# A change to a kernel

A Trainium2 kernel in Tile. Each change is traced through the code before it is run; then its result is given, and at the end why.

## The inputs

From the reference program:

~~~python
D_MODEL = 1024
BATCH = 1
SEQ = 256
DEPTH = 1
CHUNK = 64
N_HEADS_A = 4
HEAD_DIM_A = 64
WIDTH_A = N_HEADS_A * 2 * HEAD_DIM_A
Q_BLOCK = 128
N_HEADS_B = 8
HEAD_DIM_B = 64
WIDTH_B = N_HEADS_B * HEAD_DIM_B
N_PREV_CHUNKS = 8
REL_CLIP = 128
IN_COLS = 3 * WIDTH_A + 3 * WIDTH_B + 2 * D_MODEL
N_EXPERTS = 32
TOP_K = 4
D_FF = 1024
SWIGLU_ALPHA = 1.702
SWIGLU_LIMIT = 7.0
EXPERT_BLOCK = 128
DEEPNORM_ALPHA = (2 * DEPTH) ** 0.25
DEEPNORM_BETA = (8 * DEPTH) ** -0.25
LN_EPS = 1e-5
kernel_name = "hybrid_diffattn_chunkband_moe_deepnorm"
_drawn_inputs = setup_inputs
def setup_inputs(seed: int = 0) -> dict:
    key = jax.random.key(seed)
    ks = jax.random.split(key, 24)
    L, D, E, F = DEPTH, D_MODEL, N_EXPERTS, D_FF
    nrm = lambda k, shape: jax.random.normal(k, shape, jnp.float32)
    col_scale = np.ones((IN_COLS,), np.float32)
    col_scale[2 * WIDTH_A:3 * WIDTH_A] = DEEPNORM_BETA
    col_scale[3 * WIDTH_A + 2 * WIDTH_B:3 * WIDTH_A + 3 * WIDTH_B] = DEEPNORM_BETA
    return {
        "x": nrm(ks[0], (BATCH, SEQ, D)),
        "ln_in_g": 1.0 + 0.05 * nrm(ks[1], (D,)),
        "ln_in_b": 0.02 * nrm(ks[2], (D,)),
        "w_in": nrm(ks[3], (L, D, IN_COLS)) * (D ** -0.5) * jnp.asarray(col_scale),
        "b_gate": 0.02 * nrm(ks[4], (L, 2 * D)),
        "lambda_q1": 0.1 * nrm(ks[5], (L, HEAD_DIM_A)),
        "lambda_k1": 0.1 * nrm(ks[6], (L, HEAD_DIM_A)),
        "lambda_q2": 0.1 * nrm(ks[7], (L, HEAD_DIM_A)),
        "lambda_k2": 0.1 * nrm(ks[8], (L, HEAD_DIM_A)),
        "subln_w": 1.0 + 0.05 * nrm(ks[9], (L, 2 * HEAD_DIM_A)),
        "rel_bias": 0.1 * nrm(ks[10], (L, N_HEADS_B, 2 * REL_CLIP + 1)),
        "w_branch_a": nrm(ks[11], (L, WIDTH_A, D)) * (WIDTH_A ** -0.5) * DEEPNORM_BETA,
        "w_branch_b": nrm(ks[12], (L, WIDTH_B, D)) * (WIDTH_B ** -0.5) * DEEPNORM_BETA,
        "w_out": nrm(ks[13], (L, D, D)) * (D ** -0.5) * DEEPNORM_BETA,
        "ln1_g": 1.0 + 0.05 * nrm(ks[14], (L, D)),
        "ln1_b": 0.02 * nrm(ks[15], (L, D)),
        "w_router": nrm(ks[16], (L, D, E)) * (D ** -0.5),
        "b_router": 0.01 * nrm(ks[17], (L, E)),
        "w_exp_in": nrm(ks[18], (L, E, D, 2 * F)) * (D ** -0.5) * DEEPNORM_BETA,
        "b_exp_in": 0.01 * nrm(ks[19], (L, E, 2 * F)),
        "w_exp_out": nrm(ks[20], (L, E, F, D)) * (F ** -0.5) * DEEPNORM_BETA,
        "b_exp_out": 0.01 * nrm(ks[21], (L, E, D)),
        "ln2_g": 1.0 + 0.05 * nrm(ks[22], (L, D)),
        "ln2_b": 0.02 * nrm(ks[23], (L, D)),
    }
def setup_inputs(seed=0):
    import zlib
    import numpy as np
    out = dict(_drawn_inputs(seed))
    spreads = {}
    factors = {'b_gate': 8.0,
     'lambda_q1': 200.0,
     'lambda_k1': 4.376,
     'lambda_q2': 5.276,
     'lambda_k2': 7.898,
     'subln_w': 5.985,
     'rel_bias': 8.0,
     'w_branch_b': 3.266,
     'b_router': 21.388,
     'b_exp_in': 26.34,
     'b_exp_out': 8.0,
     'ln2_b': 2.913}
    for name, (base, spread) in spreads.items():
        noise = np.random.default_rng([zlib.crc32(name.encode()), seed]).standard_normal(out[name].shape)
        drawn = base * np.exp(spread * noise) if base else spread * noise
        out[name] = __import__('jax').numpy.asarray(drawn.astype(out[name].dtype))
    for name, factor in factors.items():
        out[name] = (out[name] * factor).astype(out[name].dtype)
    return out
~~~

## The kernel

This version passes the check below. Parts that the changes do not touch are left out, as marked.

~~~python
import math
from contextlib import ExitStack
import concourse.bass as bass
import concourse.tile as tile
from concourse import mybir
from concourse.masks import make_identity
from concourse._compat import with_exitstack
F32 = mybir.dt.float32
F32R = mybir.dt.float32r
BF16 = mybir.dt.bfloat16
I32 = mybir.dt.int32
AF = mybir.ActivationFunctionType
ALU = mybir.AluOpType
AX = mybir.AxisListType
ET = mybir.EngineType
PSUM = bass.MemoryType.PSUM
DRAM = bass.MemoryType.DRAM
P = 128
D = 1024
S = 256
NT = S // P
KC = D // P
# ... lines 23 to 25 left out
NE = 32
FF = 1024
CAP = 64
HALF_CAP = 32
N_FIXED = 2
# ... lines 31 to 33 left out
ALPHA = 2.0 ** 0.25
# ... lines 35 to 39 left out
def kernel_body(
    ctx: ExitStack,
# ... lines 42 to 46 left out
):
    nc = tc.nc
    V, A, G, T = nc.vector, nc.scalar, nc.gpsimd, nc.tensor
    const = ctx.enter_context(tc.tile_pool(name="const", bufs=1))
    ring_a = ctx.enter_context(tc.tile_pool(name="ring_a", bufs=5))
# ... lines 52 to 57 stand in the diff
    ps = ctx.enter_context(tc.tile_pool(name="ps", bufs=1, space=PSUM))
    n_bank = dict.fromkeys(("sc", "po", "mm", "tr"), 0)
    def bank(shape, name, tag):
        n_bank[tag] += 1
        return ps.tile(shape, F32, name=name, tag=f"{tag}{n_bank[tag] % 2}")
    def wslot(pool, name):
        return pool.tile([P, 4096], F32, name=name, tag="w")
    n_turn = [0]
    def turn_by_turn(shape, name):
        n_turn[0] += 1
        return keep.tile(shape, F32, name=name, tag=f"f{n_turn[0] % 4}")
# ... lines 69 to 78 stand in the diff
        if i % 2:
            A.copy(dst, src)
            return None
        return V.tensor_copy(dst, src)
    pows = []
    def rsqrt_eps(pool, var, shape, name):
        ve = pool.tile(shape, F32, name=f"{name}_ve", tag="rs_ve", bufs=2)
        V.tensor_scalar(ve, var, LN_EPS, None, op0=ALU.add)
        r = pool.tile(shape, F32, name=f"{name}_r", tag="rs_r", bufs=2)
        pows.append(G.tensor_tensor(r, ve, nhalf[:, :shape[1]], op=ALU.pow))
        return r
    def ln_stats(halves, name, done=0):
        st = const.tile([P, 2, 6], F32, name=f"{name}_st", tag="ln_st", bufs=2)
        for j in range(2):
            V.bn_stats(st[:, j, :], halves[j])
        mv = const.tile([P, 2], F32, name=f"{name}_mv", tag="ln_mv", bufs=2)
        V.bn_aggr(mv, st)
        return mv[:, 0:1], rsqrt_eps(const, mv[:, 1:2], [P, 1], name)
    def ln_apply(halves, mu, r, g, b, dst):
        for j in range(2):
            c = slice(j * 512, (j + 1) * 512)
            V.scalar_tensor_tensor(dst[:, c], halves[j], mu, g[j], op0=ALU.subtract, op1=ALU.mult)
        for j in range(2):
            c = slice(j * 512, (j + 1) * 512)
            last = V.scalar_tensor_tensor(dst[:, c], dst[:, c], r, b[j], op0=ALU.mult, op1=ALU.add)
        return last
    def two(ap):
        return [ap[:, j * 512:(j + 1) * 512] for j in range(2)]
    def split(hi, lo, src):
        A.copy(hi, src)
        return V.tensor_tensor(lo, src, hi, op=ALU.subtract)
    W_TAGS = (late, ("w_hi", 4), ("w_lo", 4))
    A_TAGS = (heads, ("oaT0", 1), ("oaT1", 1))
    B_TAGS = (heads, ("obT0", 1), ("obT1", 1))
    F_TAGS = (keep, ("f0", 1), ("f1", 1))
    def split_w(src, name, tags=W_TAGS, eng=V):
        got = []
        n = src.shape[1]
        step = n // 2 if tags is W_TAGS else n
        for k in range(0, n, step):
            part = src[:, k:k + step, :]
            hi, lo = [tags[0].tile(list(part.shape), F32R, name=f"{name}_{k}_{i}", tag=t, bufs=bufs)
                      for i, (t, bufs) in enumerate(tags[1:])]
            A.copy(hi, part)
            (eng[k // step % len(eng)] if isinstance(eng, tuple) else eng).tensor_tensor(lo, part, hi, op=ALU.subtract)
            got += [(hi[:, i, :], lo[:, i, :]) for i in range(step)]
        return got
    def mm3(dst, a, b, first, last):
        T.matmul(dst, a[0], b[0], start=first, stop=False)
        T.matmul(dst, a[0], b[1], start=False, stop=False)
        return T.matmul(dst, a[1], b[0], start=False, stop=last)
    ident = const.tile([P, P], F32, name="ident")
    nhalf = const.tile([P, 8], F32, name="nhalf")
    ones_row = early.tile([1, P], F32, name="ones_row")
    hr = [[keep.tile([P, 512], F32, name=f"hr{t}{j}", tag=f"t{2 * t + j}") for j in range(2)] for t in range(NT)]
    va = early.tile([P, NT, 512], F32, name="va")
    def stay_warm(n, tag="tr1"):
        pw = ps.tile([P, P], F32, name="warm", tag=tag)
        for _ in range(n):
            T.matmul(pw, ident, ident, start=True, stop=True)
# ... lines 139 to 150 stand in the diff
    wr = early.tile([P, KC, NE], F32, name="wr")
    br = early.tile([1, NE], F32, name="br")
    few = early.tile([16, 2 * P], F32, name="few")
    be_f = early.tile([P, 512], F32, name="be_f", tag="be_f")
    nc.sync.dma_start(rb, rel_bias[0])
# ... lines 156 to 162 left out
    nc.sync.dma_start(few[4:8, :], ln1_b[0].rearrange("(i c) -> i c", i=4))
    nc.sync.dma_start(be_f, b_exp_in[0].rearrange("e (a c) -> (e a) c", c=512))
    w_ka = load_w_in(1)
    make_identity(nc, ident)
    V.memset(nhalf, -0.5)
# ... lines 168 to 183 stand in the diff
        c = slice(j * 512, (j + 1) * 512)
        V.scalar_tensor_tensor(hr[t][j], xt[t][:, c], stats[t][0], gb[0][j], op0=ALU.subtract, op1=ALU.mult)
    def finish(t, j):
        V.scalar_tensor_tensor(hr[t][j], hr[t][j], stats[t][1], gb[1][j], op0=ALU.mult, op1=ALU.add)
    def turn(t, kk):
        pt = bank([P, 4, P], f"ht{t}_{kk}", "tr")
        for j in range(4):
            T.transpose(pt[:, j, :], hr[t][kk][:, j * P:(j + 1) * P], ident)
        hi, lo_ = [h[:, kk * 4:kk * 4 + 4, t * P:(t + 1) * P] for h in hT]
        A.copy(hi, pt)
        return lambda: V.tensor_tensor(lo_, pt, hi, op=ALU.subtract)
    pm_va = [bank([P, 512], f"pR2_{t}", "mm") for t in range(NT)]
    ws = {}
    def rows_part(t, k2):
        for a, b in ((0, 0), (1, 0), (0, 1)):
            for k in range(k2, k2 + 2):
                T.matmul(pm_va[t], hT[a][:, k, t * P:(t + 1) * P], ws[k2][k % 2][b],
# ... lines 201 to 228 stand in the diff
    ka = early.tile([P, HA, S], F32, name="ka")
    def first_split(u):
        w, c = ((w_qa, 0), (w_ka, 1))[u // 4]
        return split_w(w[:, :, u % 4 * P:(u % 4 + 1) * P], f"w{c}_{u % 4}", (A_TAGS, B_TAGS, W_TAGS, W_TAGS)[u % 4])
    def first_mm(u, ws):
        if u % 2 == 0:
            pm_first.append(bank([P, 2, S], f"pT{u // 4}_{u}", "mm"))
        for k in range(KC):
            mm3(pm_first[-1][:, u % 2, :], ws[k], [h[:, k, :] for h in hT], k == 0, k == KC - 1)
        if u % 2:
# ... lines 239 to 245 stand in the diff
        evac(t, va[:, t, :], pm_va[t])
    for u in range(4):
# ... lines 248 to 255 stand in the diff
    rows = const.tile([P, 2, NE], F32, name="rows")
    ext = early.tile([HB, 384], F32, name="ext")
    V.tensor_copy(ext[:, 0:256], rb[:, 255::-1])
    V.tensor_copy(ext[:, 256:384], rb[:, 0:1].to_broadcast([HB, 128]))
    V.tensor_scalar(sub08, subw, 1.0 - LAM_INIT, None, op0=ALU.mult)
    lp = early.tile([1, 2, DH], F32, name="lp")
    V.tensor_tensor(lp, lamv[:, 0::2, :], lamv[:, 1::2, :], op=ALU.mult)
    ls = early.tile([1, 2], F32, name="ls")
    V.tensor_reduce(ls, lp, axis=AX.X, op=ALU.add)
    le = early.tile([1, 2], F32, name="le")
    A.activation(le, ls, AF.Exp)
    l1 = early.tile([1, 1], F32, name="l1")
    V.tensor_tensor(l1, le[:, 0:1], le[:, 1:2], op=ALU.subtract)
    l2 = early.tile([1, 1], F32, name="l2")
    V.tensor_scalar(l2, l1, LAM_INIT, -1.0, op0=ALU.add, op1=ALU.mult)
    def small_1():
        pt = bank([P, 16 + 4 * KC + 1], "small", "tr")
        for h in range(2):
            T.transpose(pt[:, h * 16:h * 16 + 16], few[:, h * P:(h + 1) * P], ident[0:16, 0:16])
            T.transpose(pt[:, 32 + h * 8:40 + h * 8], few[0:8, h::2], ident[0:8, 0:8])
        T.matmul(pt[:, 16 + 4 * KC:], ones_row, l2, start=True, stop=True)
# ... lines 277 to 280 left out
        V.tensor_copy(nlam, pt[:, 16 + 4 * KC:])
    row = early.tile([1, 2, NE], F32, name="row")
    def small_2():
        V.tensor_tensor(wrg, wr, g1p[:, 0:KC, None].to_broadcast([P, KC, NE]), op=ALU.mult)
        pt = bank([1, 2, NE], "rows_ps", "tr")
        for i in range(2):
            for k in range(KC):
                T.matmul(pt[:, i, :], g1p[:, i * KC + k:i * KC + k + 1], wr[:, k, :],
                         start=(k == 0), stop=(k == KC - 1))
        V.tensor_scalar(row[:, 0, :], pt[:, 0, :], -1.0, None, op0=ALU.mult)
        V.tensor_tensor(row[:, 1, :], pt[:, 1, :], br, op=ALU.add)
    def small_3():
        pt = bank([P, 2, NE], "rows_all", "tr")
        T.matmul(pt, ones_row, row, start=True, stop=True)
# ... lines 295 to 297 left out
    ones_f = early.tile([P, P], F32, name="ones_f", tag="osq")
    G.memset(ones_f, 1.0)
    G.memset(ones_b, 1.0)
    G.affine_select(out=ltri, in_=ones_f, compare_op=ALU.is_gt, fill=0.0, base=0,
                    pattern=[[1, P]], channel_multiplier=-1)
    dist = turn_by_turn([P, S], "dist")
    G.iota(dist, pattern=[[-1, S]], base=P, channel_multiplier=1, allow_small_or_imprecise_dtypes=True)
    ndist = turn_by_turn([P, S], "ndist")
    V.scalar_tensor_tensor(ndist, dist, -1.0, dist, op0=ALU.mult, op1=ALU.min)
    bias_a = early.tile([P, HA, S], F32, name="bias_a")
# ... lines 308 to 321 left out
    weave.enter_context(tc.manual_schedule(engines={ET.PE, ET.DVE, ET.Activation, ET.Pool}))
# ... lines 323 to 333 left out
    def multiply(u):
        c, i = W_COLS[u // 4], u % 4
        ws = split_of.pop(u)
# ... lines 337 to 361 left out
    def lazily(pool, shape, name, tag, dt=F32):
        got = []
        def get():
            if not got:
                got.append(pool.tile(shape, dt, name=name, tag=tag))
# ... lines 367 to 376 left out
    class Probabilities:
# ... lines 378 to 382 left out
        def multiply(self, qT, kT, j0, hb, kind):
            t, n = self.t, self.n
            pm = [bank([P, hb, n], f"{self.name}_s{t}_{j0}_{c}", kind) for c in range(2)]
# ... lines 386 to 390 left out
        def less_max(self, j0, hb):
            t, n, pm = self.t, self.n, self.pm.pop(j0)
# ... lines 393 to 413 left out
    def transposed(src, name, by=None):
# ... lines 415 to 425 left out
    pb = []
# ... lines 427 to 463 left out
        V.tensor_scalar(full, pt, sub08, None, op0=ALU.mult)
# ... lines 465 to 472 left out
            be_n = early.tile([P, 512], F32, name=f"be_f{i}", tag=("obs", "be_f")[i])
# ... lines 474 to 491 left out
    def new_b():
        pb.extend(Probabilities("b", t, lambda c, j0, hb, o: bias_v[:, c, j0:j0 + hb, S - 1 - o::-1]) for t in range(NT))
    be_d = dram.tile([3, P, 512], BF16, name="be_d")
    steps = {
        0: [lambda: G.dma_start(ext_d, ext), lambda: pa[1].multiply(qa, ka, 2, 2, "sc"), lambda: differences(0),
            lambda: split_be(0)],
        1: [lambda: pa[1].less_max(0, 2), lambda: split_be(1)],
        2: [lambda: turn_a(0), lambda: pa[1].exps(0, 2), lambda: pa[1].less_max(2, 2), lambda: split_be(2),
            lambda: G.dma_start(bias_b, rising)],
# ... lines 501 to 505 left out
        9: [lambda: values_a(1), lambda: pb[0].multiply(qb(), kb(), 0, 4, "sc")],
        10: [lambda: V.memset(bias_b[0:64, :, 0:64], NEG), lambda: pb[0].less_max(0, 4), lambda: norm_a(1)],
        11: [lambda: pb[1].multiply(qb(), kb(), 0, 2, "po"), lambda: pb[0].exps(0, 4)],
        12: [lambda: finish_a(1), lambda: pb[1].less_max(0, 2), lambda: divide_b(0)],
        13: [lambda: pb[1].multiply(qb(), kb(), 2, 2, "sc"), lambda: pb[1].exps(0, 2)],
        14: [lambda: pb[1].less_max(2, 2)],
        15: [lambda: turn_b(0, 0), lambda: pb[1].exps(2, 2)],
# ... lines 513 to 537 left out
    A.activation(gates(3), gates(3), AF.Sigmoid)
# ... lines 539 to 541 left out
    obT = [o() for o in obT]
    def load_rows(src, rows, name, ring):
        w = wslot(ring, name).rearrange("p (k c) -> p k c", k=4)
        nc.sync.dma_start(w, src[rows:rows + 512, :].rearrange("(k p) c -> p k c", p=P))
        return w
# ... lines 547 to 552 stand in the diff
    b1_b = [mid.tile([P, 512], F32, name=f"b1_{n}", tag=f"t{6 + n}") for n in range(2)]
    for n in range(2):
        G.dma_start(g1_b[n], row_on_all(ln1_g[0, n * 512:(n + 1) * 512], 512))
        G.dma_start(b1_b[n], row_on_all(ln1_b[0, n * 512:(n + 1) * 512], 512))
    mgT_lo = late.tile([P, KC, S], F32R, name="mgT_lo", tag="hT_lo")
    mgT = ([late.tile([P, 4, S], F32R, name=f"mgT_hi{i}", tag=f"mg{i}") for i in range(2)],
           [mgT_lo[:, i * 4:i * 4 + 4, :] for i in range(2)])
    for i in range(0, KC, 2):
        for b, (w, oT) in enumerate(((wba, oaT), (wbb, obT))):
            ws = split_w(w[:, :, i * P:(i + 2) * P], f"wb{b}_{i}")
            pm = bank([P, 2, S], f"br{i}_{b}", "mm")
            for k in range(4):
                for j in range(2):
                    mm3(pm[:, j, :], [v[:, j * P:(j + 1) * P] for v in ws[k]], [o[:, k, :] for o in oT],
                        k == 0 and j == 0, k == 3 and j == 1)
            g = gates[b * 2 + i // 4][:, i % 4:i % 4 + 2, :]
            V.tensor_tensor(g, pm, g, op=ALU.mult)
        full, g = [gates[b * 2 + i // 4][:, i % 4:i % 4 + 2, :] for b in range(2)]
        V.tensor_tensor(full, full, g, op=ALU.add)
        split(*[m[i // 4][:, i % 4:i % 4 + 2, :] for m in mgT], full)
    es_heads.close()
    ring_d = ctx.enter_context(tc.tile_pool(name="ring_d", bufs=1))
    r1 = [keep.tile([P, D], F32, name=f"r1_{t}", tag=f"f{2 + t}") for t in range(NT)]
    pm = [[bank([P, 512], f"mo{t}_{n}", ("po", "sc")[n]) for t in range(NT)] for n in range(2)]
    def w_out_part(n, t, kk, ws):
        first, last = ((0, KC - 1), (4 + 2 * t, 3))[n]
        for k in range(kk, kk + len(ws)):
            mm3(pm[n][t], [m[k // 4][:, k % 4, t * P:(t + 1) * P] for m in mgT], ws[k - kk], k == first, k == last)
# ... lines 581 to 593 stand in the diff
    rank = const.tile([P, NT, NE], F32, name="rank")
    lg = const.tile([P, NT, NE], F32, name="lg")
    key_add = mid.tile([NE, NE], F32, name="key_add")
    G.iota(key_add, pattern=[[-1, NE]], base=NE - 1, channel_multiplier=0, allow_small_or_imprecise_dtypes=True)
    for i in range(N_FIXED):
        G.memset(key_add[:, i:i + 1], float((N_FIXED - i) << 15))
    own_index = mid.tile([NE, 1], F32, name="own_index")
    G.iota(own_index, pattern=[[0, 1]], base=0, channel_multiplier=1, allow_small_or_imprecise_dtypes=True)
    place = mid.tile([NE, NE], F32, name="place")
    G.iota(place.rearrange("p (a b) -> p a b", b=2), pattern=[[1, NE // 2], [-14, 2]], base=15, channel_multiplier=0,
           allow_small_or_imprecise_dtypes=True)
    G.memset(place[:, 0:1], 0.0)
    G.memset(place[:, NE - 1:NE], float(NE - 1))
    by_place = mid.tile([NE, NE], F32, name="by_place")
    counts = mid.tile([NE, 1], F32, name="counts")
    sel_pl = mid.tile([3 * NE, NE], BF16, name="sel_pl")
    meta = mid.tile([1, NE + 1], I32, name="meta")
    room = mid.tile([1, NE + 1], F32, name="room")
    G.iota(room[:, 0:NE].rearrange("p (a b) -> p a b", b=2), pattern=[[0, NE // 2], [CAP - HALF_CAP, 2]], base=HALF_CAP,
           channel_multiplier=0, allow_small_or_imprecise_dtypes=True)
    G.memset(room[:, 0:1], float(CAP))
    G.memset(room[:, SECOND:SECOND + 1], float(CAP + HALF_CAP))
    G.memset(room[:, NE - 1:NE], float(HALF_CAP))
    cnt_pl = mid.tile([1, NE], I32, name="cnt_pl")
# ... lines 618 to 622 left out
    pc = pr[:, NT, :]
    fold = const.tile([P, NE], F32, name="fold")
    for i in range(4):
        V.tensor_copy(fold[i * NE:(i + 1) * NE, :], ident[i * NE:(i + 1) * NE, i * NE:(i + 1) * NE])
    def residual_sum(t, q):
        T.matmul(acc[t][q // 2][:, q % 2 * 256:q % 2 * 256 + 256], alpha_id, h1[:, t, q * 256:(q + 1) * 256],
                 start=False, stop=False)
    def turn_r(t, kk, part=slice(0, 4)):
        js = range(4)[part]
        pt = bank([P, len(js), P], f"rt{t}_{kk}_{js[0]}", "tr")
        for i, j in enumerate(js):
            T.transpose(pt[:, i, :], r1[t][:, (kk * 4 + j) * P:(kk * 4 + j + 1) * P], ident)
        A.copy(rT[kk][:, part, t * P:(t + 1) * P], pt)
    def logits_part(t, kk):
        for j in range(4):
            T.matmul(p4[j * NE:(j + 1) * NE, t, :], wrg[:, kk * 4 + j, :], rT[kk][:, j, t * P:(t + 1) * P],
                     start=(kk == 0), stop=(kk == 1))
    def logits_fold(t):
        l4 = keep.tile([P, P], F32, name=f"l4_{t}", tag="t0")
        A.copy(l4, p4[:, t, :])
        T.matmul(pl[:, t, :], l4, fold, start=True, stop=True)
    def logits(t, mu, rs):
        V.scalar_tensor_tensor(lg[:, t, :], rows[:, 0, :], mu, pl[:, t, :], op0=ALU.mult, op1=ALU.add)
        V.scalar_tensor_tensor(lg[:, t, :], lg[:, t, :], rs, rows[:, 1, :], op0=ALU.mult, op1=ALU.add)
# ... lines 647 to 667 left out
        V.tensor_reduce(sm, ex, axis=AX.X, op=ALU.add)
# ... lines 669 to 677 left out
    def normal(t, m, js):
        for j in js:
            c = slice(j * 512, (j + 1) * 512)
            A.activation(h1[:, t, c], r1[t][:, c], AF.Identity, bias=m[2], scale=m[1])
    def shifted_mean(t, m):
        shift = const.tile([P, 1], F32, name=f"ln1_shift{t}", tag="shift", bufs=2)
        V.scalar_tensor_tensor(shift, m[0], -1.0, m[1], op0=ALU.mult, op1=ALU.mult)
        return m + (shift,)
    def h1_finish():
        for t in range(NT):
            for j in range(2):
                c = slice(j * 512, (j + 1) * 512)
                V.tensor_tensor(h1[:, t, c], h1[:, t, c], g1_b[j], op=ALU.mult)
                V.tensor_tensor(h1[:, t, c], h1[:, t, c], b1_b[j], op=ALU.add)
    def wo_src(n, kk):
        return wo[kk // 4][:, kk % 4:kk % 4 + 2, n * 512:(n + 1) * 512]
    def bn(t, i, n):
        V.bn_stats(ln1_st[t][:, i // n, :], r1[t][:, i * 256:(i + n) * 256])
    def aggregate(t, st, name):
        mv = const.tile([P, 2], F32, name=f"{name}_mv{t}", tag="ln_mv", bufs=2)
        V.bn_aggr(mv, st[t])
        return mv[:, 0:1], rsqrt_eps(const, mv[:, 1:2], [P, 1], f"{name}_{t}")
    def normal_on_pool(dst, src, m, g, b, name):
        shift = const.tile([P, 1], F32, name=name, tag="shift", bufs=2)
        V.scalar_tensor_tensor(shift, m[0], -1.0, m[1], op0=ALU.mult, op1=ALU.mult)
        A.activation(dst, src, AF.Identity, bias=shift, scale=m[1])
        G.tensor_tensor(dst, dst, g, op=ALU.mult)
        G.tensor_tensor(dst, dst, b, op=ALU.add)
    ln1_st = [const.tile([P, 2 + 2 * t, 6], F32, name=f"ln1_st{t}") for t in range(NT)]
    in_order = ExitStack()
    in_order.enter_context(tc.manual_schedule(engines={ET.PE, ET.DVE, ET.Activation, ET.Pool}))
    ws = {kk: split_w(wo_src(0, kk), f"wo0_{kk}") for kk in (0, 2)}
    ws1 = {4: split_w(wo_src(1, 4), "wo1_4", F_TAGS)}
    for kk in range(0, KC, 2):
        for k in range(2):
            for t in range(NT):
                w_out_part(0, t, kk + k, ws[kk][k:k + 1])
        if kk < 4:
            ws[kk + 4] = split_w(wo_src(0, kk + 4), f"wo0_{kk + 4}")
        else:
            ws1[kk - 4] = split_w(wo_src(1, kk - 4), f"wo1_{kk - 4}")
        if kk == 0:
            parts = const.tile([P, 2, 2, 512], F32R, name="wo1_6", tag="h1")
            split(parts[:, 0], parts[:, 1], wo_src(1, 6))
            ws1[6] = [(parts[:, 0, i, :], parts[:, 1, i, :]) for i in range(2)]
# ... lines 723 to 728 left out
        w_out_part(1, 0, kk, ws1[kk])
    residual(1, 0)
    bn(0, 2, 2)
    m0 = aggregate(0, ln1_st, "ln1")
    p4 = bank([P, NT, P], "p4", "po")
# ... lines 734 to 740 stand in the diff
        V.scalar_tensor_tensor(r1[1][:, d], hr[1][1][:, c], ALPHA, pm[1][1][:, c], op0=ALU.mult, op1=ALU.add)
        bn(1, 2 + q, 1)
    for k in (6, 7, 4, 5, 0, 1, 2, 3):
        last_part(0, k)
    m0 = shifted_mean(0, m0)
    last_residual(0)
# ... lines 747 to 761 stand in the diff
    normal(0, m0, (0, 1))
    logits(0, m0[0], m0[1])
    choose(0)
    last_residual(1)
# ... lines 766 to 768 left out
    oh = keep.tile([P, NT, CAP], F32, name="oh0_0", tag="t2")
    onehot(0, 0, oh, rank[:, 0, 0:1])
    turn_r(1, 1, slice(2, 4))
    logits_part(1, 1)
    m1 = shifted_mean(1, m1)
    logits_fold(1)
# ... lines 775 to 779 left out
    stay_warm(2, "po1")
    ranks(1)
    for t in range(NT):
        T.matmul(pc, ones_b, mask[:, t, :], start=(t == 0), stop=(t == NT - 1))
# ... lines 784 to 789 stand in the diff
    pxt = bank([P, 4, P], "pxt0_0", "tr")
    for q in range(4):
        T.transpose(pxt[:, q, :], xr.rearrange("r (i p j) -> r i j p", p=P, j=2)[:, q // 2, q % 2, :], ident)
    xe0 = keep.tile([P, KC, CAP], F32, name="xe0_0", tag="t1")
    for n in range(2):
        xs = xe0[:, n * 4:n * 4 + 4, :]
        g, b = [g1e[:, i, n * 4:n * 4 + 4, None].to_broadcast([P, 4, CAP]) for i in range(2)]
# ... lines 797 to 806 stand in the diff
    ring_c = ctx.enter_context(tc.tile_pool(name="ring_c", bufs=2, side="right"))
    order = (ring_b,) * 2 + (ring_a,) * 3 + (ring_d,) + (ring_a,) * 2 + (ring_c,) * 2
    n_piece = [0]
    def piece(name):
        n_piece[0] += 1
        return wslot(order[(n_piece[0] - 1) % len(order)], name)
    be = keep.tile([3 * NE, 2 * FF], BF16, name="be", tag="f0")
    G.dma_start(be, be_d.rearrange("i (e a) c -> (i e) (a c)", e=NE))
    def width(pos):
        return CAP if pos < N_FIXED or (pos % 2 and pos < NE - 1) else HALF_CAP
    def room_of(pos):
        return width(pos) + (HALF_CAP if pos == SECOND else 0)
    def nth(pos):
        if pos == NE - 1:
            return NE - N_FIXED
        return (pos - 1) // 2 if width(pos) == CAP else 14 + pos // 2
# ... lines 823 to 829 left out
    def load_in(pos, e, tiles=None):
        w1 = []
        src = of_expert(w_exp_in, e).rearrange("(i p k) f -> i p k f", p=P, k=2)
        for i in range(4):
            w = (tiles[i] if tiles else piece(f"w1_{pos}_{i}")).rearrange("p (k f) -> p k f", k=2)
            nc.sync.dma_start(w, src[i])
            w1.append(w)
        return w1
    def load_out(pos, e, tiles=None):
        w2 = []
        src = of_expert(w_exp_out, e).rearrange("(i q p k) c -> i p q k c", q=2, p=P, k=2)
        for i in range(2):
# ... lines 842 to 845 left out
            w2.append(w)
# ... lines 847 to 851 left out
    def last_norm():
        rest = const.tile([3 * NE, P], F32, name="gb2_rest", tag="alpha_id")
        part = const.tile([3 * NE, P], BF16, name="gb2_part", tag="wrg")
        G.memset(rest, 0.0)
        G.memset(gb2, 0.0)
        for i in range(3):
            for j, v in enumerate((ln2_g, ln2_b)):
                r = i * NE + j * KC
# ... lines 860 to 866 left out
    def arrange(step):
# ... lines 868 to 893 left out
        if step == 3:
            pt = ps.tile([P, 2, NT, NE], F32, name="tables_pl", tag="tr1")
# ... lines 896 to 900 left out
    def output_biases():
        beo = keep.tile([NE, D], F32, name="beo", tag="f2")
        G.dma_start(beo, b_exp_out[0])
        for t in range(NT):
            for n in range(2):
                T.matmul(acc[t][n], gateT[:, t, :], beo[:, n * 512:(n + 1) * 512], start=False, stop=False)
    def shifted(pos, base):
        if base == 0:
            return [rank[:, t, pos:pos + 1] for t in range(NT)]
        rk = const.tile([P, NT, 1], F32, name=f"rk{pos}_{base}", tag="rk", bufs=2)
        V.tensor_scalar(rk, rank[:, :, pos:pos + 1], -float(base), None, op0=ALU.add)
        return [rk[:, t, :] for t in range(NT)]
    def onehots(pos, base, w, rk, tag="t6"):
        oh = mid.tile([P, NT, w], F32, name=f"oh{pos}_{base}", tag=tag)
        for t in range(NT):
            V.tensor_scalar(oh[:, t, :], slots[:, 0, 0:w], rk[t], None, op0=ALU.is_equal)
        return oh
    def gated(pos, w, rk, og):
        for t in range(NT):
            src = slots if w == CAP else slots[:, 0:1, 0:w].to_broadcast([P, P // w, w])
            V.tensor_scalar(og[:, t].rearrange("p (a s) -> p a s", s=w), src, rk[t], gate[:, t, pos:pos + 1],
                            op0=ALU.is_equal, op1=ALU.mult)
    def gather_rows(pos, base, w, oh):
        n = D * w // P
        px = ps.tile([P, n], F32, name=f"px{pos}_{base}", tag="tr0")
# ... lines 926 to 930 left out
    def gathered(pos, base, px):
        xr = keep.tile(list(px.shape), F32, name=f"xr{pos}_{base}", tag="t0")
        A.copy(xr, px)
        return xr
    def scatter_matrix(pos, base, og, st):
        pst = ps.tile([P, NT, P], F32, name=f"pst{pos}_{base}", tag="tr0")
        for t in range(NT):
            T.transpose(pst[:, t, :], og[:, t], ident)
        V.tensor_copy(st, pst)
    def gather_T(pos, base, w, xr, xe=None):
        n = P // w
        m = KC // n
        pt = ps.tile([P, m, P], F32, name=f"pxt{pos}_{base}", tag="tr0")
        xv = xr.rearrange("r (i p j) -> r i j p", p=P, j=2)
        for q in range(m):
            T.transpose(pt[:, q, :], xv[:, q // 2, q % 2, :], ident)
        if xe is None:
# ... lines 948 to 959 stand in the diff
        if w == CAP:
            gu = [ps.tile([P, c], F32, name=f"gu{pos}_{base}_{i}", tag=f"mm{i}") for i in range(2)]
        else:
            both = ps.tile([P, 2, c], F32, name=f"gu{pos}_{base}", tag=f"mm{0 if base else pos % 2}")
            gu = [both[:, i, :] for i in range(2)]
        def add(lhsT, rows, first, last):
            if w == CAP:
# ... lines 967 to 972 left out
        def biases(first):
            sel = sel_be if pos < N_FIXED else sel_pl
            add(sel[:, pos:pos + 1].to_broadcast([3 * NE, w]), be.rearrange("p (i f) -> p i f", i=2), first, not first)
# ... lines 976 to 978 left out
        for k in range(KC):
            if before:
                before(k)
            add(xe[:, k, :], w1[k // 2][:, k % 2, :].rearrange("p (i f) -> p i f", i=2), late_biases and k == 0,
                not late_biases and k == KC - 1)
# ... lines 984 to 986 left out
    def act(pos, base, gu, both=None, sg=None):
        c = gu[0].shape[-1]
        if both is None:
            both = keep.tile([P, 2, c], F32, name=f"a{pos}_{base}", tag="f1")
            sg = keep.tile([P, c], F32, name=f"sg{pos}_{base}", tag="t2")
        g, u = both[:, 0, :], both[:, 1, :]
        V.tensor_scalar(g, gu[0], SW_LIMIT, None, op0=ALU.min)
        A.activation(sg, g, AF.Sigmoid, scale=SW_ALPHA)
        V.tensor_scalar(u, gu[1], SW_LIMIT, -SW_LIMIT, op0=ALU.min, op1=ALU.max)
        V.scalar_tensor_tensor(u, u, 1.0, g, op0=ALU.add, op1=ALU.mult)
        V.tensor_tensor(u, u, sg, op=ALU.mult)
        return u
    def act_T(pos, base, w, a, aT=None):
        m = KC * w // P
        pt = ps.tile([P, m, P], F32, name=f"pt{pos}_{base}", tag="tr0" if base else "tr1")
        av = a.rearrange("r (q p j) -> r q j p", p=P, j=2)
        for q in range(m):
            T.transpose(pt[:, q, :], av[:, q // 2, q % 2, :], ident)
        if aT is None:
            aT = keep.tile([P, m, P], F32, name=f"aTe{pos}_{base}", tag="t3")
        A.copy(aT, pt)
        return aT
    def gemm2(pos, base, w, aT, w2):
        py = ps.tile([P, 512], F32, name=f"py{pos}_{base}", tag="tr0" if base else "tr1")
# ... lines 1011 to 1021 left out
    def results(y, py):
        A.copy(y[:, 0:256], py[:, 0:256])
        V.tensor_copy(y[:, 256:], py[:, 256:])
    def scatter(st, y, first=False):
        for t in range(NT):
            for n in range(2):
                r = slice(n * 64, n * 64 + 64)
                T.matmul(acc[t][n], st[r, t, :], y[r, :], start=first, stop=False)
    class Further:
        def __init__(self, pos, base):
            self.at = pos, base
            own = keep.tile([P, D], F32, name=f"own{pos}_{base}", tag="f2")
# ... lines 1034 to 1036 left out
            self.st = own[:, 768:1024].rearrange("p (t s) -> p t s", t=NT)
            more = mid.tile([P, 512], F32, name=f"more{pos}_{base}", tag="t7")
            self.xe = more[:, 0:256].rearrange("p (k s) -> p k s", k=KC)
            self.aT = more[:, 0:256].rearrange("p (j s) -> p j s", j=2)
            self.sg = more[:, 256:512]
# ... lines 1042 to 1050 left out
        def second(self, w2):
            scatter_matrix(*self.at, self.og, self.st)
            py = gemm2(*self.at, HALF_CAP, act_T(*self.at, HALF_CAP, self.a, self.aT), w2)
            A.copy(self.y, py)
        def add(self):
            scatter(self.st, self.y)
    BRANCHING = [ET.PE, ET.Activation, ET.DVE, ET.SP]
    def beyond():
        again = [piece(f"again{i}") for i in range(4)]
        with tc.If(n_beyond > 0, preferred_fallthrough_block=False):
            for pos in range(NE):
                most = S if pos < N_FIXED else min(S, 4 * S // nth(pos))
# ... lines 1063 to 1065 left out
                n_e = nc.values_load(cnt_pl[0:1, pos:pos + 1], engines=BRANCHING, min_val=0, max_val=S)
                with ExitStack() as nest:
                    for base in bases:
                        nest.enter_context(tc.If(n_e > base, preferred_fallthrough_block=False))
                        e = expert(pos)
                        block = Further(pos, base)
                        block.gather()
                        block.turn()
                        block.first(load_in(pos, e, again))
                        block.second(load_out(pos, e, again))
# ... lines 1076 to 1081 stand in the diff
    on_sp.enter_context(tc.manual_schedule(engines={ET.SP}))
    xe = xe0
    for pos in range(NE):
        more = pos + 1 < NE
        w = width(pos)
        w1, w2 = load(pos)
        if pos:
            results(y_of[:, (pos - 1) % 2], py)
# ... lines 1090 to 1096 stand in the diff
            oh = onehots(pos + 1, 0, width(pos + 1), shifted(pos + 1, 0)) if more else None
        if pos:
            prepare()
        def before(k):
# ... lines 1101 to 1103 left out
            if pos == 0 and k == 2:
                for t in range(NT):
                    gate_values(t, ex[t])
                h1_finish()
                work = mid.tile([P, 512], F32, name="og", tag="t5")
                og = work[:, 0:256].rearrange("p (t s) -> p t s", t=NT)
# ... lines 1110 to 1117 stand in the diff
            block.first(w1)
        xr = gather_rows(pos + 1, 0, width(pos + 1), oh) if more else None
        if pos:
            scatter(st_of[:, (pos - 1) % 2], y_of[:, (pos - 1) % 2], pos == 1)
        if pos == 8:
            for t in range(NT):
                for q in range(4):
                    residual_sum(t, q)
        if pos == 20:
            n_beyond = nc.values_load(meta[0:1, NE:NE + 1], engines=BRANCHING, min_val=0, max_val=NE)
        if pos == 12:
# ... lines 1129 to 1134 stand in the diff
        if pos + 1 == SECOND:
            block = Further(SECOND, CAP)
            block.gather()
        py = gemm2(pos, 0, w, aT, w2)
        if pos + 1 == SECOND:
            block.turn()
        if pos == SECOND:
            block.second(w2)
            block.add()
# ... lines 1144 to 1153 stand in the diff
        for n in range(2):
            V.bn_stats(bs[t][:, n, :], acc[t][n])
# ... lines 1156 to 1166 stand in the diff
    store(0, 1)
    finished(1, 0)
# ... lines 1169 to 1176 stand in the diff
        "subln_w", "rel_bias", "w_branch_a", "w_branch_b", "w_out", "ln1_g", "ln1_b",
        "w_router", "b_router", "w_exp_in", "b_exp_in", "w_exp_out", "b_exp_out", "ln2_g", "ln2_b"]
_OUTS = [((1, 256, 1024), "float32")]
def kernel(**inputs):
    import numpy as _np
# ... lines 1182 to 1187 left out
    for name in _INS:
        a = _np.ascontiguousarray(inputs[name])
        arrays[f"in_{name}_dram"] = a
        args.append(nc.dram_tensor(f"in_{name}_dram", a.shape, _mybir.dt.from_np(a.dtype), kind="ExternalInput").ap())
    for i, (shape, dtype) in enumerate(_OUTS):
        dt = _mybir.dt.from_np(_np.dtype(dtype))
        args.append(nc.dram_tensor(f"out_{i}_dram", shape, dt, kind="ExternalOutput").ap())
# ... lines 1195 to 1199 left out
~~~

## The check

Each version is built for the chip and then run in the instruction-level simulator with its race detector on. The run must end, and the outputs must be finite and agree with the reference within bounds. A version can fail by a data race, a semaphore race, a deadlock, NaN or inf, wrong values, a read of memory that it has not written, or a refusal by the build. The simulator fills memory that was never written with NaN and refuses most reads of bytes that still belong to an earlier tile. Tile gives a tile its slot at its first write; tiles of one tag take their slots in the order in which the code first writes them, while other ready work may be reordered; a deadlock over slots is found when the kernel is built. The race detector takes semaphore waits and drains, with what follows from them, as order. Queue order serves between TensorE's matmuls and transposes, except in the row-tile case below; on another engine it does not order a compute instruction's write after an earlier compute instruction's read, whatever the distance. It also counts as data races, when nothing orders them, two engines on one PSUM bank and 32-partition quadrant, reads included; two matmuls from different row tiles of one tiling mode into one bank and quadrant; and two Pool instructions in which different Q7 cores both read or both write the same 16 partitions, the cores being counted from each operand's start partition. A wait on an engine's compute instruction covers its earlier compute instructions. Most reads of SBUF or PSUM bytes last written under another tensor's name are refused, padding included.

## Change 1, to the kernel above

~~~diff
--- before.py
+++ after.py
@@ -52,6 +52,8 @@
     dram = ctx.enter_context(tc.tile_pool(name="dram", bufs=1, space=DRAM))
     es_late, es_heads, es_early = ExitStack(), ExitStack(), ExitStack()
     keep = ctx.enter_context(tc.tile_pool(name="keep", bufs=1))
+    edge = ctx.enter_context(tc.tile_pool(name="edge", bufs=1, side="right"))
+    edge.tile([P, 56], F32, name="edge")
     late = es_late.enter_context(tc.tile_pool(name="late", bufs=1, side="right"))
     heads = es_heads.enter_context(tc.tile_pool(name="heads", bufs=1, side="right"))
     early = es_early.enter_context(tc.tile_pool(name="early", bufs=1, side="right"))
@@ -69,10 +71,12 @@
     def row_on_all(v, n=D):
         return bass.AP(tensor=v.tensor, offset=v.offset, ap=[[0, P], [1, n]])
     w_in_v = w_in[0].rearrange("(k p) c -> p k c", p=P)
-    def load_w_in(c, parts=1):
+    def load_w_in(c, parts=1, between=None):
         w = wslot(ring_a, f"win{c}").rearrange("p (k c) -> p k c", k=KC)
         n = KC // parts
         for k in range(0, KC, n):
+            if k == n and between:
+                between()
             nc.sync.dma_start(w[:, k:k + n, :], w_in_v[:, k:k + n, c * 512:(c + 1) * 512])
         return w
     def evac(i, dst, src):
@@ -139,12 +143,14 @@
     head = ExitStack()
     head.enter_context(tc.manual_schedule(engines={ET.PE, ET.DVE, ET.Activation, ET.Pool, ET.SP}))
     xt = [turn_by_turn([P, D], f"x{t}") for t in range(NT)]
-    gb_in = early.tile([4, 512], F32, name="gb_in", tag="obs")
-    nc.sync.dma_start(xt[0], x[0, 0:P, :])
+    gb_in = early.tile([P, 512], F32, name="gb_in", tag="obs")
+    G.memset(gb_in, 0.0)
+    for c, eng in ((slice(0, 512), nc.sync), (slice(512, 1024), A)):
+        eng.dma_start(xt[0][:, c], x[0, 0:P, c])
     nc.sync.dma_start(gb_in[0:2, :], ln_in_g.rearrange("(j c) -> j c", j=2))
     nc.sync.dma_start(gb_in[2:4, :], ln_in_b.rearrange("(j c) -> j c", j=2))
-    nc.sync.dma_start(xt[1], x[0, P:S, :])
-    w_va, w_qa = load_w_in(2, parts=2), load_w_in(0)
+    w_va = load_w_in(2, parts=4, between=lambda: nc.sync.dma_start(xt[1], x[0, P:S, :]))
+    w_qa = load_w_in(0)
     rb = early.tile([HB, 2 * REL + 1], F32, name="rb")
     subw = early.tile([P, 1], F32, name="subw")
     lamv = early.tile([1, 4, DH], F32, name="lamv")
@@ -168,16 +174,23 @@
     V.memset(ones_row, 1.0)
     A.activation(ones_row, ones_row, AF.Exp, scale=0.0)
     stay_warm(8)
-    sel = late.tile([4, 4, P], F32R, name="sel", tag="hT_lo")
-    V.tensor_copy(sel, ident[0:4, 0:4, None].to_broadcast([4, 4, P]))
-    gbs = [late.tile([4, 512], F32R, name=f"gbs{i}", tag=f"mg{i}") for i in range(2)]
+    sel = late.tile([P, 4, P], F32R, name="sel", tag="hT_lo")
+    V.tensor_copy(sel, ident[:, 0:4, None].to_broadcast([P, 4, P]))
+    alpha_id = const.tile([P, P], F32, name="alpha_id", tag="alpha_id")
+    V.tensor_scalar(alpha_id, ident, ALPHA, None, op0=ALU.mult)
+    sel_be = const.tile([3 * NE, NE], BF16, name="sel_be")
+    for i in range(3):
+        V.tensor_copy(sel_be[i * NE:(i + 1) * NE, :], ident[i * NE:(i + 1) * NE, i * NE:(i + 1) * NE])
+    slots = const.tile([P, 2, CAP], F32, name="slots")
+    G.iota(slots, pattern=[[0, 2], [1, CAP]], base=1, channel_multiplier=0, allow_small_or_imprecise_dtypes=True)
+    gbs = [late.tile([P, 512], F32R, name=f"gbs{i}", tag=f"mg{i}") for i in range(2)]
     split(*gbs, gb_in)
     gb = [[bank([P, 512], f"gb_in{i}{j}", ("sc", "po")[i]) for j in range(2)] for i in range(2)]
     for i in range(2):
         for n in range(2):
             for j in range(2):
                 T.matmul(gb[i][j], sel[:, i * 2 + j, :], gbs[n], start=(n == 0), stop=(n == 1))
-    stay_warm(8)
+    stay_warm(6)
     hT = (const.tile([P, KC, S], F32R, name="hT_hi", tag="h1"), late.tile([P, KC, S], F32R, name="hT_lo", tag="hT_lo"))
     stats = [ln_stats(two(xt[0]), "ln0_0")]
     def centre(t, j):
@@ -201,28 +214,44 @@
                          start=(k == 0 and a == 0 and b == 0), stop=(k == KC - 1 and b == 1))
     def split_va(k2, tags, eng):
         ws[k2] = split_w(w_va[:, k2:k2 + 2, :], f"w2_{k2}", tags, eng)
+    def large(t, a, ks):
+        for k in ks:
+            T.matmul(pm_va[t], hT[a][:, k, t * P:(t + 1) * P], ws[k // 2 * 2][k % 2][0],
+                     start=(a == 0 and k == 0), stop=False)
+    def small(t, ks):
+        for k in ks:
+            T.matmul(pm_va[t], hT[0][:, k, t * P:(t + 1) * P], ws[k // 2 * 2][k % 2][1],
+                     start=False, stop=(k == KC - 1))
     for t, j in ((0, 0), (0, 1)):
         centre(t, j)
     for t, j in ((0, 0), (0, 1)):
         finish(t, j)
     split_va(0, A_TAGS, G)
     split_va(2, B_TAGS, G)
-    stats.append(ln_stats(two(xt[1]), "ln0_1"))
+    st1 = const.tile([P, 2, 6], F32, name="ln0_1_st", tag="ln_st", bufs=2)
+    V.bn_stats(st1[:, 0, :], two(xt[1])[0])
     lo00, lo01 = turn(0, 0), turn(0, 1)
+    lo00()
+    V.bn_stats(st1[:, 1, :], two(xt[1])[1])
+    lo01()
+    mv1 = const.tile([P, 2], F32, name="ln0_1_mv", tag="ln_mv", bufs=2)
+    V.bn_aggr(mv1, st1)
+    stats.append((mv1[:, 0:1], rsqrt_eps(const, mv1[:, 1:2], [P, 1], "ln0_1")))
     centre(1, 0)
     centre(1, 1)
-    lo00()
-    lo01()
-    rows_part(0, 0)
+    large(0, 0, range(4))
+    large(0, 1, range(4))
     finish(1, 0)
     finish(1, 1)
-    split_va(4, W_TAGS, V)
-    rows_part(0, 2)
+    split_va(4, W_TAGS, G)
+    split_va(6, W_TAGS, V)
+    large(0, 0, range(4, 8))
+    large(0, 1, range(4, 8))
+    small(0, range(6))
     lo10, lo11 = turn(1, 0), turn(1, 1)
-    split_va(6, W_TAGS, G)
+    small(0, range(6, 8))
     lo10()
     lo11()
-    rows_part(0, 4)
     rows_part(1, 0)
     rows_part(1, 2)
     qa = early.tile([P, HA, S], F32, name="qa")
@@ -239,7 +268,6 @@
             evac(u // 2, (qa, ka)[u // 4][:, u % 4 - 1:u % 4 + 1, :], pm_first[-1])
     pm_first = []
     fs = [first_split(0), first_split(1)]
-    rows_part(0, 6)
     rows_part(1, 4)
     rows_part(1, 6)
     for t in range(NT):
@@ -248,8 +276,8 @@
         fs.append(first_split(u + 2))
         first_mm(u, fs[u])
     bg = const.tile([P, 16], F32, name="bg")
-    sub08 = const.tile([P, 1], F32, name="sub08")
-    nlam = const.tile([P, 1], F32, name="nlam")
+    two_cols = const.tile([P, 2], F32, name="two_cols")
+    sub08, nlam = two_cols[:, 0:1], two_cols[:, 1:2]
     g1p = early.tile([P, 2 * KC], F32, name="g1p")
     g1e = const.tile([P, 2, KC], F32, name="g1e")
     wrg = const.tile([P, KC, NE], F32, name="wrg", tag="wrg")
@@ -547,6 +575,7 @@
     wba = load_rows(w_branch_a[0], 0, "wba", ring_a)
     wbb = load_rows(w_branch_b[0], 0, "wbb", ring_a)
     mid = ctx.enter_context(tc.tile_pool(name="mid", bufs=1))
+    mid.tile([P, 8], F32, name="mid_pad")
     ring_b = ctx.enter_context(tc.tile_pool(name="ring_b", bufs=2))
     wo = [load_rows(w_out[0], i * 512, f"wo{i}", ring_a) for i in range(2)]
     g1_b = [mid.tile([P, 512], F32, name=f"g1_{n}", tag=f"t{4 + n}") for n in range(2)]
@@ -581,13 +610,6 @@
     def residual(n, t):
         c = slice(n * 512, (n + 1) * 512)
         V.scalar_tensor_tensor(r1[t][:, c], hr[t][n], ALPHA, pm[n][t], op0=ALU.mult, op1=ALU.add)
-    slots = const.tile([P, 2, CAP], F32, name="slots")
-    G.iota(slots, pattern=[[0, 2], [1, CAP]], base=1, channel_multiplier=0, allow_small_or_imprecise_dtypes=True)
-    sel_be = const.tile([3 * NE, NE], BF16, name="sel_be")
-    for i in range(3):
-        V.tensor_copy(sel_be[i * NE:(i + 1) * NE, :], ident[i * NE:(i + 1) * NE, i * NE:(i + 1) * NE])
-    alpha_id = const.tile([P, P], F32, name="alpha_id", tag="alpha_id")
-    V.tensor_scalar(alpha_id, ident, ALPHA, None, op0=ALU.mult)
     gate = const.tile([P, NT, NE], F32, name="gate")
     mask = const.tile([P, NT, NE], BF16, name="mask")
     mask_f = const.tile([P, NT, NE], F32, name="mask_f")
@@ -734,7 +756,7 @@
     def last_part(q, k):
         c = slice(q * 256, (q + 1) * 256)
         a, b = [m[k // 4][:, k % 4, P:2 * P] for m in mgT], ws1[k // 2 * 2][k % 2]
-        mm3(pm[1][1][:, c], a, [v[:, c] for v in b], k == 6, k == 3)
+        mm3(pm[1][1][:, c], a, [v[:, c] for v in b], k == (6, 4)[q], k == 3)
     def last_residual(q):
         c = slice(q * 256, (q + 1) * 256)
         d = slice(512 + q * 256, 512 + (q + 1) * 256)
@@ -747,15 +769,14 @@
     rT = [keep.tile([P, 4, S], F32, name=f"rT{i}", tag=f"f{i}") for i in range(2)]
     turn_r(0, 0)
     turn_r(0, 1)
-    for k in (6, 7, 4, 5):
+    for k in (4, 5, 6, 7, 0):
         last_part(1, k)
     h1 = const.tile([P, NT, D], F32, name="h1", tag="h1")
     logits_part(0, 0)
     logits_part(0, 1)
     turn_r(1, 0)
-    last_part(1, 0)
+    last_part(1, 1)
     logits_fold(0)
-    last_part(1, 1)
     last_part(1, 2)
     turn_r(1, 1, slice(0, 2))
     last_part(1, 3)
@@ -784,6 +805,10 @@
     stay_warm(2, "po1")
     onehot(0, 1, oh, rank[:, 1, 0:1])
     gather_part(1)
+    keys = const.tile([NE, 4, NE], F32, name="keys", tag="wrg")
+    V.scalar_tensor_tensor(keys[:, 0, :], pc[0:NE, :], float(NE), key_add, op0=ALU.mult, op1=ALU.add)
+    V.tensor_tensor(keys[:, 1, :], pc[0:NE, :], ident[0:NE, 0:NE], op=ALU.mult)
+    V.tensor_reduce(counts, keys[:, 1, :], axis=AX.X, op=ALU.add)
     stay_warm(3, "po1")
     xr = keep.tile([P, 512], F32, name="xr0_0", tag="t0")
     A.copy(xr, px)
@@ -797,10 +822,6 @@
         V.tensor_tensor(xs, pxt[:, :, n * CAP:(n + 1) * CAP], g, op=ALU.mult)
         V.tensor_tensor(xs, xs, b, op=ALU.add)
     stay_warm(4, "po1")
-    keys = const.tile([NE, 4, NE], F32, name="keys", tag="wrg")
-    V.scalar_tensor_tensor(keys[:, 0, :], pc[0:NE, :], float(NE), key_add, op0=ALU.mult, op1=ALU.add)
-    V.tensor_tensor(keys[:, 1, :], pc[0:NE, :], ident[0:NE, 0:NE], op=ALU.mult)
-    V.tensor_reduce(counts, keys[:, 1, :], axis=AX.X, op=ALU.add)
     ex = [gate_exp(t) for t in range(NT)]
     acc = [[bank([P, 512], f"acc{t}{n}", ("po", "sc")[t]) for n in range(2)] for t in range(NT)]
     es_late.close()
@@ -948,12 +969,12 @@
             xe = keep.tile([P, KC, w], F32, name=f"xe{pos}_{base}", tag="t1")
         A.copy(xe.rearrange("p (n m) s -> p n m s", n=n), pt.rearrange("p m (n s) -> p n m s", n=n))
         return xe
-    def spread(i):
-        pb = ps.tile([P, 512], F32, name=f"gb2_{i}", tag="tr0")
+    def spread(i, tag="tr0"):
+        pb = ps.tile([P, 512], F32, name=f"gb2_{i}", tag=tag)
         for c in range(4):
             T.matmul(pb[:, c * P:(c + 1) * P], sel_be[:, i * 4 + c:i * 4 + c + 1].to_broadcast([3 * NE, P]), gb2,
                      start=True, stop=True)
-        A.copy((g2, b2)[i // 2][i % 2], pb)
+        return pb
     def gemm1(pos, base, w, xe, w1, before=None):
         n = P // w
         c = FF // n
@@ -1076,6 +1097,7 @@
                         block.add()
     og = gateT = st_of = None
     rankT = keep.tile([NE, NT, P], F32, name="rankT", tag="t3")
+    b2 = []
     y_of = keep.tile([P, 2, 512], F32, name="y", tag="f3")
     arrange(0)
     on_sp = ExitStack()
@@ -1090,7 +1112,7 @@
         if not more:
             beyond()
             g2 = two(keep.tile([P, D], F32, name="g2", tag="f2"))
-            b2 = [mid.tile([P, 512], F32, name=f"b2_{n}", tag=f"t{6 + n}") for n in range(2)]
+            b2_0 = mid.tile([P, 512], F32, name="b2_0", tag="t6")
         def prepare():
             nonlocal oh
             gated(pos, w, shifted(pos, 0), og)
@@ -1110,8 +1132,11 @@
                 gateT = work[0:NE, 256:512].rearrange("p (t s) -> p t s", t=NT)
                 st_of = mid.tile([P, 2, NT, P], F32, name="st", tag="t4")
                 prepare()
-            if not more and 0 < k < 5:
-                spread(k - 1)
+            if not more and 0 < k < 3:
+                A.copy(g2[k - 1], spread(k - 1))
+            if not more and k == 3:
+                b2.append(spread(2, "mm0"))
+                A.copy(b2_0, b2[0])
         gu = gemm1(pos, 0, w, xe, w1, before)
         a = act(pos, 0, gu)
         if pos == SECOND:
@@ -1129,6 +1154,8 @@
             output_biases()
             last_norm()
         scatter_matrix(pos, 0, og, st_of[:, pos % 2])
+        if not more:
+            b2.append(spread(3))
         aT = act_T(pos, 0, w, a)
         if more:
             xe = gather_T(pos + 1, 0, width(pos + 1), xr)
@@ -1144,10 +1171,11 @@
     y, st = y_of[:, (NE - 1) % 2], st_of[:, (NE - 1) % 2]
     bs = [const.tile([P, 2, 6], F32, name=f"ln2_st{t}", tag=f"ln1_st{t}") for t in range(NT)]
     results(y, py)
-    for t in range(NT):
-        for n in range(2):
-            r = slice(n * 64, n * 64 + 64)
-            T.matmul(acc[t][n], st[r, t, :], y[r, :], start=False, stop=True)
+    for c in (slice(0, 256), slice(256, 512)):
+        for t in range(NT):
+            for n in range(2):
+                r = slice(n * 64, n * 64 + 64)
+                T.matmul(acc[t][n][:, c], st[r, t, :], y[r, c], start=False, stop=c.stop == 512)
     r2 = piece("r2")[:, 0:2 * D].rearrange("p (t n c) -> p t n c", t=NT, n=2)
     m = []
     for t in range(NT):
@@ -1156,11 +1184,11 @@
         m.append(aggregate(t, bs, "ln2"))
     def centred(t, n):
         V.scalar_tensor_tensor(r2[:, t, n], acc[t][n], m[t][0], g2[n], op0=ALU.subtract, op1=ALU.mult)
-    def finished(t, n):
-        V.scalar_tensor_tensor(r2[:, t, n], r2[:, t, n], m[t][1], b2[n], op0=ALU.mult, op1=ALU.add)
-    def store(t, n, eng=nc.sync):
-        eng.dma_start(out[0, t * P:(t + 1) * P, n * 512:(n + 1) * 512], r2[:, t, n])
-    normal_on_pool(r2[:, 0, 0], acc[0][0], m[0], g2[0], b2[0], "ln2_shift")
+    def finished(t, n, c=slice(0, 512)):
+        V.scalar_tensor_tensor(r2[:, t, n, c], r2[:, t, n, c], m[t][1], b2[n][:, c], op0=ALU.mult, op1=ALU.add)
+    def store(t, n, eng=nc.sync, c=slice(0, 512)):
+        eng.dma_start(out[0, t * P:(t + 1) * P, n * 512 + c.start:n * 512 + c.stop], r2[:, t, n, c])
+    normal_on_pool(r2[:, 0, 0], acc[0][0], m[0], g2[0], b2_0, "ln2_shift")
     centred(0, 1)
     centred(1, 0)
     finished(0, 1)
@@ -1169,8 +1197,10 @@
     store(1, 0)
     store(0, 0, A)
     centred(1, 1)
-    finished(1, 1)
-    store(1, 1)
+    for i in range(2):
+        c = slice(i * 256, i * 256 + 256)
+        finished(1, 1, c)
+        store(1, 1, (A, nc.sync)[i], c)
     on_sp.close()
     in_order.close()
 _INS = ["x", "ln_in_g", "ln_in_b", "w_in", "b_gate", "lambda_q1", "lambda_k1", "lambda_q2", "lambda_k2",
~~~

### Trace

1. Hunks in order.
 - `edge` pool (right side) with one [P,56] tile, 224 bytes.
 - `load_w_in` gains `between`.
 - `gb_in` grows to 128 partitions with a Pool memset; xt[0] is loaded in two halves on SP and Activation; xt[1] goes inside the w_va load.
 - `sel` and `gbs` grow to 128 partitions; `alpha_id`, `sel_be`, `slots` move up; `stay_warm(6)`.
 - Token tile 0 of the va product is reordered through `large`/`small`.
 - `sub08` and `nlam` become columns of `two_cols`; `mid_pad` is added.
 - `last_part` order and start flag change.
 - `keys` and `counts` move earlier.
 - `spread` returns PSUM; b2 stays in PSUM (tags mm0, tr0), with SBUF copy `b2_0`.
 - The last scatter and the last store are split in halves.

2. `edge` and `mid_pad` are never written or read, so no access to them can be wrong. Growth is 224 + 32 bytes. A total cannot be formed, since pool tiles stand in omitted lines. `edge` opens before `late`, so the right-hand stack still closes in order.

3. `load_w_in(2, parts=4, ...)`: n = 2, k = 0, 2, 4, 6. `k == n` holds only at k = 2, so xt[1] is loaded exactly once, after the first piece. With parts=1, n = 8 and k = 0 only; `between` is None there anyway.

4. Does anything read unwritten rows of `gb_in`? `G.memset(gb_in, 0.0)` covers 128 x 512, then DMAs overwrite rows 0:2 and 2:4; Tile orders these overlapping writes. `split(*gbs, gb_in)` therefore reads defined data in all rows. `sel` copies `ident[:, 0:4, None]`, after `make_identity` in code. Product: out[m,c] = sum over p of ident[p, i*2+j] * gbs[p,c] = row i*2+j. Rows 4 to 127 give 0 * 0. Row 0 is g's first half, row 3 b's second, as before. sel is 2 KiB per partition in the 8 KiB hT_lo tag, gbs 2 KiB in 4 KiB tags.

5. Moved constants: `alpha_id` and `sel_be` read `ident` on matching partition starts 0, 32, 64, with one SBUF tensor input. `slots` comes from iota alone. The alpha_id tag is shown again only for `gb2_rest` in `last_norm` at pos 12, after `residual_sum` at pos 8 has read alpha_id. Whether an omitted line uses that tag earlier cannot be seen.

6. va product, t = 0.
 - `large(0, 0, range(4))` takes hi x w_hi for k 0 to 3, with start only at k = 0. `large(0, 1, range(4))` takes lo x w_hi, needing `lo00()`, which precedes it.
 - Then k 4 to 7 for both, needing `lo01()` and ws[4], ws[6], all traced earlier. `small` covers hi x w_lo for k 0..5 and 6..7, stopping at k = 7.
 - That is 24 matmuls, each term once. All `rows_part(0, ...)` calls are gone, so nothing is doubled. pm_va[0] and pm_va[1] are in mm1 and mm0, so one start does not clear the other's bits.

7. Can slots there deadlock under the manual order? ws[0] and ws[2] hold the oaT and obT tags. Their last readers are `rows_part(1, 0)` and `rows_part(1, 2)`, which precede `first_split(0)` and `first_split(1)` in code. W_TAGS: with n = 2, step is 1, so ws[4] takes two of four buffers and ws[6] the other two; first_split(2) follows `rows_part(1, 6)`. turn(0,0), turn(0,1) hold the two tr banks; turn(1,0) needs lo00, already behind in Vector order and dependent only on PE and Activation work ahead. `centre(1, 0)` follows the append to `stats`; the pow on Pool follows splits 0 and 2, which need only loads and Activation copies. No cycle.

8. `two_cols`: each column is written before use, by the tensor_scalar into sub08 and `V.tensor_copy(nlam, ...)`. The columns are disjoint under one name.

9. `last_part`: q = 0 still runs 6,7,4,5,0,1,2,3 with start at 6. q = 1 runs 4,5,6,7,0, then 1, 2, 3: eight distinct k, start at 4, stop at 3. The PSUM page of the Trainium skill says a start clears bits over the whole bank but leaves data. Half 0 is complete by then, so its sums survive. Slot question: rT[0], rT[1] take f0, f1, which ws1[4] holds until last_part(1,5). The rT copies wait for that; PE reaches 4 and 5 after only two turn_r groups, which fill two tr banks and need no rT. `logits_part(0, 0)`, the first to wait, comes after them. The h1 tag is freed by last_part(1,7), before `normal(0, ...)`.

10. `keys` takes the wrg tag; wrg's last reader, `logits_part(1, 1)`, is earlier. `pc` was produced by the ones_b matmuls just before, and `key_add` much earlier. Each Vector op has at most one PSUM input.

11. b2 in PSUM, pos = 31 (width 32).
 - gemm1 there uses tag mm{31 % 2} = mm1, one bank. `spread(2, "mm0")` takes the bank of pos 30's gu, finished by act(30); `beyond()` blocks on mm0 are also earlier in code. Nothing later takes mm0.
 - tr0 sequence: spread(0), spread(1), each copied by Activation; pst31 copied by Vector; then `spread(3)`. Afterwards act_T and gemm2 with base 0 use tr1, while gather_rows and gather_T run only if `more`. b2[1] survives.
 - List order: spread(2) at k = 3, spread(3) after gemm1, so b2[0] and b2[1] are right.

12. Is every b2 operand legal? `finished` has r2 in SBUF and b2[n] in PSUM: one PSUM tensor input on Vector. Pool cannot access PSUM, and `normal_on_pool(..., b2_0, ...)` passes the SBUF copy; g2 is SBUF. `b2_0` uses t6, whose onehots for pos 31 were consumed at pos 30. Could Activation's copy of mm0 collide with Vector's read? Vector's read follows acc, which follows PE reading y, whose first half comes from a later Activation copy. That chain orders them.

13. Final scatter: two column halves of each acc bank; y columns 0:256 from Activation, 256:512 from Vector, both under y_of. Rows 0:64 go only to acc[t][0], 64:128 to acc[t][1], so the two row tiles in this loop never share a bank. `stop` only on the second half: the PSUM page says last_mm has no observable effect, and the branch product with `k == 3 and j == 1` has the same form.

14. Last store: c = 0:256 and 256:512; destination columns 512..768 and 768..1024 of out. Each DMA depends on its own `finished`.

15. Weighing: no fault was found. The riskiest new access is Vector's read of b2[1] in tr0 at the tail; it is closed by act_T and gemm2 choosing tr1 for base 0, with gathers skipped when not `more`. Remaining doubt lies in the unwritten padding tiles, the unseen space total and the omitted lines. Forecast: the version should pass.

Verdict before the run: it passes the check (chance of passing: 84 in 100).

### Result

The version passed the check.

## Why change 1 passed

A near version deadlocked:

~~~text
DeadlockException: Deadlock detected!
Tile rT0_2373 (needed by I-2380, InstTensorCopy from kernel.py::657) is waiting for a slot of tag 'f0' of pool 'keep' (bufs=1); all of that tag's slots are held by wo1_4_0_0_2236.
If the tiles on a line above must be live at the same time, raise bufs= for their tag or give some of them another tag.
  line 1229, in kernel: with _tile.TileContext(nc) as tc:
~~~

From that version to this one:

~~~diff
--- before.py
+++ after.py
@@ -757,5 +757,5 @@
         c = slice(q * 256, (q + 1) * 256)
         a, b = [m[k // 4][:, k % 4, P:2 * P] for m in mgT], ws1[k // 2 * 2][k % 2]
-        mm3(pm[1][1][:, c], a, [v[:, c] for v in b], k == 6, k == 3)
+        mm3(pm[1][1][:, c], a, [v[:, c] for v in b], k == (6, 4)[q], k == 3)
     def last_residual(q):
         c = slice(q * 256, (q + 1) * 256)
@@ -763,23 +763,19 @@
         V.scalar_tensor_tensor(r1[1][:, d], hr[1][1][:, c], ALPHA, pm[1][1][:, c], op0=ALU.mult, op1=ALU.add)
         bn(1, 2 + q, 1)
-    for k in (6, 7, 4, 5):
+    for k in (6, 7, 4, 5, 0, 1, 2, 3):
         last_part(0, k)
+    m0 = shifted_mean(0, m0)
+    last_residual(0)
     rT = [keep.tile([P, 4, S], F32, name=f"rT{i}", tag=f"f{i}") for i in range(2)]
     turn_r(0, 0)
     turn_r(0, 1)
-    for k in (0, 1, 2, 3):
-        last_part(0, k)
-    m0 = shifted_mean(0, m0)
-    last_residual(0)
+    for k in (4, 5, 6, 7, 0):
+        last_part(1, k)
     h1 = const.tile([P, NT, D], F32, name="h1", tag="h1")
     logits_part(0, 0)
     logits_part(0, 1)
-    for k in (6, 7):
-        last_part(1, k)
-    logits_fold(0)
-    for k in (4, 5, 0):
-        last_part(1, k)
     turn_r(1, 0)
     last_part(1, 1)
+    logits_fold(0)
     last_part(1, 2)
     turn_r(1, 1, slice(0, 2))
~~~

The easiest place to break is the tail of the `w_out` product, in its second column half. `rT0` takes tag `f0` of `keep`, with one buffer. That slot still holds `wo1_4`, split under `F_TAGS`, and the last readers of both parts are `last_part(1, 4)` and `last_part(1, 5)`. PE runs in written order under `manual_schedule`. `for k in (4, 5, 6, 7, 0):` now stands before `logits_part(0, 0)`, the first PE work that reads `rT[0]`. The two `turn_r(0, ...)` groups ahead of it write only PSUM on PE, so PE reaches those readers and the slot is freed.

In the near version the `last_part(1, k)` calls began with `for k in (6, 7):`, after `logits_part(0, 0)` and `logits_part(0, 1)`; `for k in (4, 5, 0):` came later still. So the copy into `rT0` waits for PE to finish with `wo1_4`, while PE waits at `logits_part(0, 0)` for that copy. The message names this pair of tiles: `rT0_2373` waiting for `f0`, held by `wo1_4_0_0_2236`. The copy named is likely the `A.copy` in `turn_r(0, 0)`. The rule used here, that `f0` is freed only after the last readers of `wo1_4`, comes from the message and the code's order.

The trace in hindsight. The forecast was right. Step 9 decided it: it named `f0` and `f1` as held "until last_part(1,5)" and found `logits_part(0, 0)` after that point, which rules out the exact cycle of the near version. Recounted: 24 matmuls for va token tile 0 (16 large, 8 small), eight distinct k in the second half, 224 and 32 pad bytes, all hold. Step 5 rested on left-out lines for other uses of the `alpha_id` tag, and step 2 on an unformed space total; the pass settles both for this build. Nothing was run on a chip.

To carry over. When a change reorders matmuls on an engine held to written order, check for each single-buffer tag that the old tile's last reader stands before the first instruction on that engine that needs the new tile.
